# Hybrid block with delta-rule branch, decayed-score branch and feed-forward layer

A Trainium2 kernel in Tile, and a series of changes to it. Each change is traced through the code, then its result is given.

In `feature_major` and `token_major`, weights stream from DRAM through raw tiles, are split into high and low parts, and feed three matmuls per product in `mm3`, accumulating in the four `psm` banks. For the first branch, `keys` and `base_inverse` prepare `kf`, `kd`, `mt` and the 32-row diagonal blocks of `rt`; each `double_blocks` call then completes eight of the 32 matrices in `rt`. The loop over `g2` runs `recurrence` for two heads at a time, gates the result with `zz`, turns it into the `og` pair and, from the second trip on, puts the projection of the group before into `acc`. Later parts compute the second branch, mix both and run the feed-forward layer. Semaphores are generated from the tile accesses, so what the code itself settles is the order in which tiles of one tag claim a limited number of slots.

## The inputs

The reference program's inputs, by name, type and shape:

~~~text
x: float32 [1, 512, 1024]
norm_mix_pre: float32 [1, 1024]
norm_mix_post: float32 [1, 1024]
norm_mlp_pre: float32 [1, 1024]
norm_mlp_post: float32 [1, 1024]
w_in: float32 [1, 1024, 14352]
conv_a: float32 [1, 4, 4096]
a_log: float32 [1, 8]
dt_bias: float32 [1, 8]
norm_a: float32 [1, 256]
norm_b: float32 [1, 2048]
w_br_a: float32 [1, 2048, 1024]
w_br_b: float32 [1, 2048, 1024]
w_out: float32 [1, 1024, 1024]
w_up: float32 [1, 1024, 4096]
w_down: float32 [1, 4096, 1024]
~~~

## The kernel

This version passes the check below. Parts that the changes do not touch are left out, as marked.

~~~python
import itertools
from contextlib import ExitStack
import numpy as np
import concourse.bass as bass
import concourse.tile as tile
from concourse import mybir
from concourse._compat import with_exitstack
F32 = mybir.dt.float32
F32R = mybir.dt.float32r
I32 = mybir.dt.int32
BF16 = mybir.dt.bfloat16
AF = mybir.ActivationFunctionType
ALU = mybir.AluOpType
PSUM = bass.MemoryType.PSUM
DRAM = bass.MemoryType.DRAM
P = 128
T = 512
D = 1024
EPS = 1e-6
OFF_QA, OFF_KA, OFF_VA, OFF_ZA = 0, 1024, 2048, 4096
OFF_BA = 6144
OFF_QB, OFF_KB, OFF_VB, OFF_GB = 6160, 7184, 8208, 10256
OFF_GA, OFF_GBR = 12304, 13328
DFF = 4096
def shape_constants():
# ... lines 26 to 39 left out
    for h in range(4):
        lg = np.float64(np.log1p(-np.exp2(np.float32(-5.0 - h))).astype(np.float32))
        dec.append(np.where(same | past, np.exp(lg * np.maximum(dist, 0)), 0.0) / 16.0)
    decay = np.stack(dec).astype(np.float32)
    return {
# ... lines 45 to 49 left out
def hybrid_block_kernel(ctx: ExitStack, tc: tile.TileContext, a: dict, out: bass.AP):
# ... lines 51 to 55 left out
    cp = ctx.enter_context(tc.tile_pool(name="cp", bufs=1))
    ring = ctx.enter_context(tc.tile_pool(name="ring", bufs=3))
# ... lines 58 to 61 left out
    act = ctx.enter_context(tc.tile_pool(name="act", bufs=2))
    sm = ctx.enter_context(tc.tile_pool(name="sm", bufs=2))
    seen, passed = (sm.tile([1, 80], F32, tag=f"mark{i}", name="mark", bufs=1) for i in range(2))
    psm = ctx.enter_context(tc.tile_pool(name="psm", bufs=4, space=PSUM))
    psx = ctx.enter_context(tc.tile_pool(name="psx", bufs=4, space=PSUM))
    dr = ctx.enter_context(tc.tile_pool(name="dr", bufs=2, space=DRAM))
    def mm3(ps, lhs, rhs, first, last):
        lh, ll = lhs
        rh, rl = rhs
        nc.tensor.matmul(ps, lh, rh, start=first, stop=False)
        nc.tensor.matmul(ps, lh, rl, start=False, stop=False)
        return nc.tensor.matmul(ps, ll, rh, start=False, stop=last)
    def weights(src, k0, nk, c0, ncols, keep=None, paced=True):
        n = nk * ncols
        i = next(loads)
        pool, tag = raw_pools[i % len(raw_pools)]
        raw = pool.tile([P, 1024], F32, tag=tag, name="raw", bufs=2)
        load = nc.sync.dma_start(
            raw[:, :n].rearrange("p (k c) -> p k c", k=nk),
            src[k0 * P : (k0 + nk) * P, c0 : c0 + ncols].rearrange("(k p) c -> p k c", p=P),
        )
        copies, adds = trickle.pop(0) if paced and i >= 13 and trickle else ([], [])
        with tc.issue_after(load.ins):
            for copy in copies:
                copy()
        wts = split_weights(raw, n, nk, keep, 200 if i >= 6 else 0)
        for pair in adds:
            k = next(marks)
            nc.scalar.copy(seen[:, k : k + 1], wts[0][0:1, 0, 0:1])
            mark = nc.gpsimd.tensor_copy(passed[:, k : k + 1], seen[:, k : k + 1])
            with tc.issue_after(mark.ins):
                accumulate(*pair)
        return wts
    def accumulate(dst, src):
        tc.keep_in_program_order(nc.gpsimd.dma_start(dst, src, accum_op=ALU.add))
    def split_weights(raw, n, nk, keep=None, ahead=200):
        if keep is None:
            hi = ring.tile([P, 1024], F32R, tag="whi", name="whi")
            lo = ring.tile([P, 1024], F32R, tag="wlo", name="wlo")
        else:
            hi, lo = keep
        with tc.high_priority(ahead):
            nc.scalar.copy(hi[:, :n], raw[:, :n])
            nc.vector.tensor_tensor(lo[:, :n], raw[:, :n], hi[:, :n], ALU.subtract)
# ... lines 106 to 109 left out
    class BlockSums:
        def __init__(self, src, c1, c2, tag, krow0=0):
            def block(kh, c):
                rows = slice((krow0 + 4 * kh) * P, (krow0 + 4 * kh + 4) * P)
                return src[rows, c : c + 512].rearrange("(k p) c -> p k c", p=P)
            self.w12, self.first = block(0, c2), [block(0, c1), block(0, c1), block(1, c2), block(1, c1)]
            self.t = [dr.tile([P, 4, 512], F32, tag=f"{tag}{i}", name="sums", bufs=1) for i in range(4)]
        def copies(self):
            def copy(i, k):
                nc.sync.dma_start(self.t[i][:, k : k + 2, :], self.first[i][:, k : k + 2, :])
            return [lambda i=i, k=k: copy(i, k) for i in (2, 1, 3, 0) for k in (0, 2)]
        def adds(self):
            for i, k in itertools.product((2, 0, 1, 3), (0, 2)):
                src = (self.w12, self.t[2], self.w12, self.t[1])[i]
                yield self.t[i][:, k : k + 2, :], src[:, k : k + 2, :]
        def weights(self, i, ks, keep=None):
            return block_weights(self.t[i - 1][:, 2 * ks : 2 * ks + 2, :], keep)
    def block_weights(block, keep=None):
        n = next(loads)
        pool, tag = raw_pools[n % len(raw_pools)]
        raw = pool.tile([P, 1024], F32, tag=tag, name="raw", bufs=2)
        nc.sync.dma_start(raw.rearrange("p (k c) -> p k c", k=2), block)
        return split_weights(raw, 1024, 2, keep)
    def seven(src, c1, c2, sums, product, temp, out, krow0=0):
        def bank(pool):
            if pool is psx:
                return [psx.tile([P, T], F32, tag="dl", name="dl", bufs=3) for _ in range(2)]
            return [psm.tile([P, T], F32, tag="mm", name="mm") for _ in range(2)]
        def plain(pss, x, kh, c, first):
            for ks in range(2):
                product(pss, x, ks, weights(src, krow0 + 4 * kh + 2 * ks, 2, c, 512, paced=False), first)
        def summed(pss, x, i, first):
            for ks in range(2):
                product(pss, x, ks, sums.weights(i, ks), first)
# ... lines 144 to 168 left out
    def seven_rows(src, c1, c2, sums, product, temp, acc, done, keeps, krow0):
        def bank(pool, tag, bufs):
            return [pool.tile([P, T], F32, tag=tag, name=tag, bufs=bufs) for _ in range(2)]
        def plain(pss, x, kh, c, first):
            for ks in range(2):
                product(pss, x, ks, weights(src, krow0 + 4 * kh + 2 * ks, 2, c, 512, paced=False), first)
        def summed(pss, x, i, first):
            for ks in range(2):
                product(pss, x, ks, sums.weights(i, ks), first)
        def row_by_row(pss, x, i, first, then):
            wts = [sums.weights(i, ks, next(keeps)) for ks in range(2)]
            for t in range(2):
                for ks in range(2):
                    product(pss, x, ks, wts[ks], first, [t])
                then(t)
        def add(th, ch, u, op, rows=range(2)):
            for t in rows:
                dst = acc(2 * th + t, ch)
                nc.vector.tensor_tensor(dst, dst, u[t], op)
        p1, u2 = temp("p1"), temp("u2")
        a = bank(psx, "dl", 3)
        plain(a, "11", 0, c1, True)
        with tc.high_priority(400):
            for t in range(2):
                nc.scalar.copy(p1[t], a[t])
        b = bank(psm, "mm", 4)
        summed(b, "s2", 2, True)
        with tc.high_priority(400):
            for t in range(2):
                nc.vector.tensor_tensor(u2[t], p1[t], b[t], ALU.add)
        c = bank(psm, "mm", 4)
        summed(c, "s1", 1, True)
        with tc.high_priority(400):
            add(1, 1, c, ALU.add)
        add(0, 1, u2, ALU.subtract)
        plain(a, "12", 1, c1, False)
        add(0, 0, a, ALU.add)
        plain(c, "s4", 1, c2, False)
        for t in range(2):
            add(0, 1, c, ALU.add, [t])
            done(t, (0, 1))
        add(1, 1, u2, ALU.subtract)
        add(1, 0, u2, ALU.add)
        d = bank(psx, "dl", 3)
        def right(t):
            with tc.high_priority(400):
                add(1, 1, d, ALU.subtract, [t])
        def left(t):
            with tc.high_priority(100):
                add(1, 0, d, ALU.add, [t])
            done(2 + t, (1, 0))
        row_by_row(d, "s3", 3, True, right)
        row_by_row(d, "22", 4, False, left)
    def row_product(quarters):
        pinned = [False]
        def product(pss, x, ks, wts, first, rows=range(2)):
            wh, wl = wts
            xh, xl = quarters[x]
            for t in rows:
                tt = slice(t * P, (t + 1) * P)
                for kk in range(2):
                    k = 2 * ks + kk
                    lhs, rhs = (xh[:, k, tt], xl[:, k, tt]), (wh[:, kk, :], wl[:, kk, :])
                    for i in range(3):
                        m = nc.tensor.matmul(
                            pss[t], lhs[i // 2], rhs[i % 2],
                            start=first and k + i == 0, stop=k + i == 5, skip_group_check=not first,
                        )
                        if pinned[0]:
                            tc.keep_in_program_order(m)
                        pinned[0] = True
        return product
    steps = []
    def feature_major(src, xs, c0, ncols, kts, krow0=0, paced=True):
        nf = ncols // P
        pss = [psm.tile([P, xs[0].shape[2]], F32, tag="mm", name="mm") for _ in range(nf)]
        step = 1024 // ncols
        for k0 in range(0, kts, step):
            wh, wl = weights(src, krow0 + k0, step, c0, ncols, paced=paced)
            for f in range(nf):
                fs = slice(f * P, (f + 1) * P)
                for kk in range(step):
                    kt = k0 + kk
                    done = mm3(
                        pss[f],
                        (wh[:, kk, fs], wl[:, kk, fs]),
                        (xs[0][:, kt, :], xs[1][:, kt, :]),
                        kt == 0,
                        kt == kts - 1,
                    )
            steps.append(done)
        return pss
    def token_major(src, lhs, c0, kts, krow0=0):
        pss = [psm.tile([P, T], F32, tag="mm", name="mm") for _ in range(4)]
        for k0 in range(0, kts, 2):
            wh, wl = weights(src, krow0 + k0, 2, c0, 512)
            for t in range(4):
                tt = slice(t * P, (t + 1) * P)
                for kk in range(2):
                    kt = k0 + kk
                    mm3(
                        pss[t],
                        [x[:, tt] for x in lhs(kt)],
                        (wh[:, kk, :], wl[:, kk, :]),
                        kt == 0,
                        kt == kts - 1,
                    )
        return pss
    def x_tile(kt):
        return [x[:, kt, :] for x in xs]
    def rsqrt(xv, n, name):
        yi = sm.tile([P, n], I32, tag=f"rs_i{n}", name="rs_i")
        y = sm.tile([P, n], F32, tag=f"rs_{name}", name="rs_y")
        t = sm.tile([P, n], F32, tag=f"rs_t{n}", name="rs_t")
# ... lines 283 to 289 left out
    def split_from(ps, hi, lo, scale):
        done = nc.scalar.activation(hi, ps, AF.Copy, scale=scale)
        nc.vector.scalar_tensor_tensor(lo, ps, scale, hi, ALU.mult, ALU.subtract)
        return done
    cmat = cp.tile([P, 3 * P], F32, name="cmat")
    ident, tri = cmat[:, 0:P], cmat[:, P : 2 * P]
    ab = cp.tile([P, 16], F32, name="ab")
    ones = cp.tile([P, P], F32, name="ones")
    nc.vector.memset(ones, 1.0)
    later = cp.tile([P, P], F32R, name="later")
    vecs = cp.tile([P, 18], F32, name="vecs")
    convw = cp.tile([P, P], F32, name="convw")
    na, nb = vecs[:, 0:2], vecs[:, 2:18]
    def transpose(ps, src):
        nc.tensor.transpose(ps, src, ident)
    xs = [act.tile([P, 8, T], F32R, tag="actT", name="actT") for _ in range(2)]
    acc = cp.tile([P, 8, T], F32, name="acc")
    eg = cp.tile([P, 4, 8], F32, name="eg")
    neg_eg = cp.tile([P, 4, 8], F32, name="neg_eg")
    egl = cp.tile([P, 4, 8], F32, name="egl")
    beta = cp.tile([P, 4, 8], F32, name="beta")
    ghi = cp.tile([P, 4, 8], F32, name="ghi")
    glo = cp.tile([P, 4, 8], F32, name="glo")
    def root(v):
        n = v.shape[1]
        y = sm.tile([P, n], F32, tag=f"nr_y{n}", name="nr_y")
        nc.scalar.activation(y, v, AF.Sqrt)
        nc.vector.reciprocal(y, y)
        t = sm.tile([P, n], F32, tag=f"nr_t{n}", name="nr_t")
# ... lines 319 to 322 left out
    def rows_to_features(xn, t, dst):
        tt = slice(t * P, (t + 1) * P)
        for half in range(2):
            ps = psx.tile([P, 4, P], F32, tag="dl", name="tr", bufs=3)
# ... lines 327 to 332 left out
    with tc.tile_pool(name="xp", bufs=2) as xp:
        one = xp.tile([1, P], F32, name="one", bufs=1)
        nc.vector.memset(one, 1.0)
        warm = xp.tile([P, T], BF16, name="warm", bufs=1)
        nc.vector.memset(warm, 0.0)
        first = xp.tile([1, 1], F32, name="first", bufs=1)
        nc.scalar.activation(first, one[:, 0:1], AF.Sqrt)
        nc.scalar.dma_start(ident, a["c_mat"][:, 0:P])
        wm_in = xp.tile([8, P], F32, name="wm_in", bufs=1)
        nc.scalar.dma_start(wm_in, a["norm_mix_pre"][0].rearrange("(k c) -> k c", c=P))
        pw = psx.tile([P, T], F32, tag="dl", name="dl", bufs=3)
        for _ in range(16):
            nc.tensor.matmul(pw, warm[:, 0:P], warm, start=True, stop=True)
        xts = [xp.tile([P, D], F32, tag="x", name="x", bufs=4) for _ in range(4)]
        wba = xp.tile([P, 8, 16], F32, name="wba", bufs=1)
        def normed(pair):
            for i in range(2):
                x = xts[2 * pair + i]
                junk = xp.tile([P, D], BF16, tag="junk", name="junk")
                v = xp.tile([P, 1], F32, tag="xv", name="xv")
# ... lines 353 to 362 left out
        def key_weights(k2):
            return weights(w_in, 2 * k2, 2, OFF_KA, 512)
        def load_rows(pair):
            for t in (2 * pair, 2 * pair + 1):
                nc.sync.dma_start(xts[t], x_d[t * P : (t + 1) * P, :])
# ... lines 368 to 370 left out
        vecs_in = xp.tile([P, P], F32, name="vecs_in")
# ... lines 372 to 374 left out
        conv_in = xp.tile([P, P], F32, name="conv_in")
# ... lines 376 to 378 left out
        wcol = xp.tile([P, 8], F32, name="wcol", bufs=1)
        pv = psx.tile([P, 4, P], F32, tag="dl", name="tr", bufs=3)
        nc.tensor.transpose(pv[:, 0, 0:8], wm_in, ident[0:8, 0:8])
        nc.vector.tensor_copy(wcol, pv[:, 0, 0:8])
        pba = psx.tile([P, 4, P], F32, tag="tr", name="pba", bufs=1).rearrange("p c n -> p (c n)")[0:32, :]
        pk0 = [psm.tile([P, T], F32, tag="mm", name="mm") for _ in range(4)]
        def token_features(pair):
            tt = slice(2 * pair * P, (2 * pair + 2) * P)
            done = []
            for k2 in range(4):
                ps = psx.tile([P, 2, 256], F32, tag="dl", name="tr", bufs=3)
# ... lines 390 to 421 left out
        wba2 = xp.tile([P, 8, 32], F32R, name="wba2", bufs=1)
# ... lines 423 to 428 left out
        pv = psx.tile([P, 4, P], F32, tag="dl", name="tr", bufs=3)
# ... lines 430 to 439 left out
        baT = xp.tile([32, T], F32, tag="baT", name="baT")
        nc.scalar.copy(baT, pba)
        pb = psx.tile([P, 4, P], F32, tag="dl", name="tr", bufs=3)
        for c in range(4):
            nc.tensor.transpose(pb[:, c, 0:32], baT[:, c * P : (c + 1) * P], ident[0:32, 0:32])
        ba = xp.tile([P, 4, 16], F32, tag="ba", name="ba")
# ... lines 446 to 450 left out
        z = xp.tile([P, 4, 8], F32, tag="sp_z", name="sp_z")
        dt_b = ab[:, 8:16].unsqueeze(1).to_broadcast([P, 4, 8])
        nc.vector.tensor_tensor(z, ba[:, :, 8:16], dt_b, ALU.add)
        e = xp.tile([P, 4, 8], F32, tag="sp_e", name="sp_e")
        nc.vector.scalar_tensor_tensor(e, z, -1.0, z, ALU.mult, ALU.max)
        nc.scalar.activation(e, e, AF.Exp, scale=-1.0)
        u = xp.tile([P, 4, 8], F32, tag="sp_u", name="sp_u")
        nc.vector.tensor_scalar(u, e, 1.0, None, ALU.add)
        lnu = xp.tile([P, 4, 8], F32, tag="sp_l", name="sp_l")
        nc.scalar.activation(lnu, u, AF.Ln)
        um1 = xp.tile([P, 4, 8], F32, tag="sp_m", name="sp_m")
# ... lines 462 to 466 left out
        ea = xp.tile([P, 8], F32, tag="sp_a", name="sp_a")
        tc.keep_in_program_order(nc.scalar.activation(ea, ab[:, 0:8], AF.Exp))
        g = xp.tile([P, 4, 8], F32, tag="sp_g", name="sp_g")
# ... lines 470 to 472 left out
        ghr = xp.tile([P, 4, 8], F32R, tag="sp_h", name="sp_h")
# ... lines 474 to 476 left out
        pg = psx.tile([P, 4, P], F32, tag="tr", name="tr", bufs=1)
# ... lines 478 to 485 left out
        first_keys(3, key_weights(3), [0, 1])
    def silu_rows(pss, zz):
        for t in range(4):
            th = zz[:, t, :]
            nc.scalar.activation(th, pss[t], AF.Tanh, scale=0.5)
            nc.vector.scalar_tensor_tensor(th, th, 1.0, pss[t], ALU.add, ALU.mult)
    def gate_rows(zz, o_t):
        for t in range(4):
            for ap, rs, cs in o_t(t):
                nc.vector.scalar_tensor_tensor(ap, ap, rs, zz[:, t, cs], ALU.mult, ALU.mult)
    def gated_features(o_t, norms):
        og = [act.tile([P, 4, T], F32R, tag="og", name="og") for _ in range(2)]
        for f in range(4):
            ps = psx.tile([P, 4, P], F32, tag="tr", name="tr", bufs=1)
            for t in range(4):
                transpose(ps[:, t, :], o_t.feature(t, f))
            split_from(ps.rearrange("p t c -> p (t c)"), og[0][:, f, :], og[1][:, f, :], norms(f))
        return og
    def branch_partial(w, og, krow0, paced=True):
        for half in range(2):
            yield half, feature_major(w, og, half * 512, 512, 4, krow0, paced)
    class Rows:
        def __init__(self, rows, feature):
            self.rows, self.feature = rows, feature
        def __call__(self, t):
            return self.rows(t)
    def conv_silu(ps, ch, dst, pool):
        raw = padded[next(convs) % 2]
        y = pool.tile([P, T], F32, tag="c_y", name="c_y", bufs=2)
        th = raw[:, 3 : T + 3]
        nc.scalar.copy(raw[:, 3 : T + 3], ps)
        def tap(j):
            return convw[:, j * 32 + ch : j * 32 + ch + 1]
# ... lines 519 to 526 left out
    def to_tokens(src):
        pt = psx.tile([P, 4, P], F32, tag="tr", name="tr", bufs=1)
        for c in range(4):
            transpose(pt[:, c, :], src[:, c * P : (c + 1) * P])
        return pt
    def sum_squares(pt, dst, junk):
        for c in range(4):
            nc.scalar.activation(junk[:, 0:P], pt[:, c, :], AF.Square, accum_out=dst[:, c : c + 1])
    def decays(h, pool, tag="dt", bufs=1):
        pd = psx.tile([P, T], F32, tag="dl", name="dl", bufs=3)
        for src in (ghi, glo):
            tg = pool.tile([P, 4, P], F32R, tag="tg", name="tg", bufs=2)
# ... lines 539 to 541 left out
        dt = pool.tile([P, 4, P], F32, tag=tag, name="dt", bufs=bufs)
        nc.scalar.activation(dt, pd.rearrange("p (c n) -> p c n", c=4), AF.Exp)
        return dt
    def ya_partial(g2, og):
        for half, pss in branch_partial(w_br[0], og, 4 * g2, g2 < 3):
            for f in range(4):
                dst = acc[:, half * 4 + f, :]
                if g2 == 0:
                    nc.scalar.copy(dst, pss[f])
                else:
                    added = nc.vector.tensor_tensor(dst, dst, pss[f], ALU.add)
        return added if g2 else None
    with tc.tile_pool(name="pa", bufs=1) as pa:
        kf = pa.tile([P, 8, T], F32, name="kf")
        kd = pa.tile([P, 32, P], F32, name="kd")
        rt = pa.tile([P, 32, P], F32, name="rt")
        rinv = pa.tile([P, 32], F32, name="rinv")
        br = pa.tile([P, 32], F32, name="br")
        mt = acc.rearrange("p k t -> p (k t)").rearrange("p (n c) -> p n c", c=P)
        nc.gpsimd.memset(rt, 0.0)
        dt_d = dr.tile([8, P, 4, P], F32, tag="dt", name="dt_d", bufs=1)
        def keys(g4, pool, pss=None):
            ssk = pool.tile([P, 16], F32, tag="ssk", name="ssk")
            ns = slice(16 * g4, 16 * g4 + 16)
            pss = pss or feature_major(w_in, xs, OFF_KA + g4 * 512, 512, 8)
            for i in range(4):
                h = 4 * g4 + i
                conv_silu(pss[i], 8 + h, kf[:, h, :], pool)
                pt = to_tokens(kf[:, h, :])
                junk = pool.tile([P, 256], BF16, tag="junk", name="junk")
                sum_squares(pt, ssk[:, 4 * i : 4 * i + 4], junk)
                nc.scalar.copy(kd[:, 4 * h : 4 * h + 4, :], pt)
            nc.vector.tensor_scalar(ssk, ssk, EPS, None, ALU.add)
            r = rsqrt(ssk, 16, "k")
            beta_g = beta[:, :, 4 * g4 : 4 * g4 + 4].transpose([0, 2, 1])
            nc.vector.tensor_tensor(
                br[:, ns].rearrange("p (h c) -> p h c", h=4), beta_g, r.rearrange("p (h c) -> p h c", h=4), ALU.mult
            )
            nc.vector.tensor_tensor(br[:, ns], br[:, ns], r, ALU.mult)
            nc.vector.tensor_tensor(rinv[:, ns], r, ssk, ALU.mult)
            for i in range(4):
                h = 4 * g4 + i
                dt = decays(h, pool, "st", 2)
                pk = psx.tile([P, 4, P], F32, tag="dl", name="dl", bufs=3)
                for c in range(4):
                    kc = kf[:, h, c * P : (c + 1) * P]
                    nc.tensor.matmul(pk[:, c, :], kc, kc, start=True, stop=True)
                for c in range(4):
                    n = 4 * h + c
                    nc.vector.scalar_tensor_tensor(
                        mt[:, n, :], pk[:, c, :], br[:, n : n + 1], dt[:, c, :], ALU.mult, ALU.mult
                    )
                k4 = kd[:, 4 * h : 4 * h + 4, :]
                nc.vector.tensor_tensor(k4, k4, dt[:, :, P - 1 : P].to_broadcast([P, 4, P]), ALU.mult)
                nc.scalar.dma_start(dt_d[h], dt)
        def base_inverse(pool):
            scr_m, scr_r, scr_t = (dr.tile([4, 32, 1024], F32, tag=f"scr{i}", name="scr", bufs=1) for i in range(3))
            for b in range(4):
                bs = slice(32 * b, 32 * b + 32)
                nc.gpsimd.dma_start(scr_m[b].rearrange("n (m c) -> m n c", m=32), mt[bs, :, bs])
            mrb = act.tile([P, 2, 1024], F32, tag="og", name="mrb")
            mb, rb = mrb[:, 0, :], mrb[:, 1, :]
            nc.gpsimd.memset(rb, 0.0)
            nc.gpsimd.memset(rb[:, 0:1024:33], 1.0)
            nc.gpsimd.dma_start(mb, scr_m.rearrange("b n e -> (b n) e"))
            tmp = pool.tile([P, 256], F32, tag="vn", name="tmp")
            mb3 = mb.rearrange("p (m c) -> p m c", m=32)
            rb3 = rb.rearrange("p (c i) -> p c i", c=32)
            for j in range(31):
                nr, ni = 31 - j, j + 1
                t3 = tmp[:, : nr * ni].rearrange("p (c i) -> p c i", c=nr)
                nc.vector.tensor_tensor(
                    t3,
                    mb3[:, j, j + 1 : 32].unsqueeze(2).to_broadcast([P, nr, ni]),
                    rb3[:, j, 0:ni].unsqueeze(1).to_broadcast([P, nr, ni]),
                    ALU.mult,
                )
                nc.vector.tensor_tensor(rb3[:, j + 1 : 32, 0:ni], rb3[:, j + 1 : 32, 0:ni], t3, ALU.subtract)
            nc.vector.tensor_copy(mb3, rb3.transpose([0, 2, 1]))
            nc.gpsimd.dma_start(scr_t.rearrange("b n e -> (b n) e"), mb)
            nc.gpsimd.dma_start(scr_r.rearrange("b n e -> (b n) e"), rb)
            for b in range(4):
                bs = slice(32 * b, 32 * b + 32)
                nc.gpsimd.dma_start(rt[bs, :, bs], scr_t[b].rearrange("n (m c) -> m n c", m=32))
            return scr_r
        def double_blocks(pool, scr_r, m0):
            rn = pool.tile([P, 8, 64], F32, tag="tg", name="rn", bufs=2)
            nc.gpsimd.memset(rn, 0.0)
            for b in range(3):
                bs = slice(32 * b, 32 * b + 32)
                cs = slice(32 * (b % 2), 32 * (b % 2) + 32)
                nc.gpsimd.dma_start(
                    rn[bs, :, cs], scr_r[b, m0 : m0 + 8].rearrange("n (m c) -> m n c", m=32)
                )
            def bank(w):
                ps = psx.tile([P, T], F32, tag="dl", name="dl", bufs=3)
                return ps[:, : 8 * w].rearrange("p (n c) -> p n c", n=8)
            pairs = [(slice(b, b + 32), slice(b + 32, b + 64)) for b in (0, 64)]
            ns = slice(m0, m0 + 8)
            y = pool.tile([P, 8, 64], F32, tag="dt", name="y")
            p1 = bank(32)
            for n in range(8):
                for lo, hi in pairs:
                    nc.tensor.matmul(p1[hi, n, :], mt[lo, m0 + n, hi], rn[lo, n, 0:32], start=True, stop=True)
            for lo, hi in pairs:
                nc.vector.tensor_copy(y[hi, :, 0:32], p1[hi])
            p2 = bank(32)
            mid = slice(32, 64)
            for n in range(8):
                for lo, hi in pairs:
                    nc.tensor.matmul(p2[lo, n, :], y[hi, n, 0:32], rt[hi, m0 + n, hi], start=True, stop=True)
                nc.tensor.matmul(p2[mid, n, :], rt[mid, m0 + n, mid], y[mid, n, 0:32], start=True, stop=True)
            for lo, hi in pairs:
                nc.vector.tensor_scalar(rt[lo, ns, hi], p2[lo], -1.0, None, ALU.mult)
            hi = slice(32, 64)
            nc.vector.tensor_scalar(rn[hi, :, 0:32], p2[hi], -1.0, None, ALU.mult)
            lo, hi = slice(0, 64), slice(64, 128)
            p3 = bank(64)
            for n in range(8):
                nc.tensor.matmul(p3[hi, n, :], mt[lo, m0 + n, hi], rn[lo, n, :], start=True, stop=True)
            nc.vector.tensor_copy(y[hi], p3[hi])
            p4 = bank(64)
            for n in range(8):
                nc.tensor.matmul(p4[lo, n, :], y[hi, n, :], rt[hi, m0 + n, hi], start=True, stop=True)
            nc.vector.tensor_scalar(rt[lo, ns, hi], p4[lo], -1.0, None, ALU.mult)
        def values(g2, pool):
            h0 = 2 * g2
            vt = pool.tile([P, 2, 4, 256], F32, tag="vt", name="vt", bufs=2)
            pss = feature_major(w_in, xs, OFF_VA + h0 * 256, 512, 8)
            for f in range(4):
                hh, half = f // 2, f % 2
                pt = to_tokens(conv_silu(pss[f], 16 + 2 * h0 + f, None, pool))
                nc.vector.tensor_tensor(
                    vt[:, hh, :, half * P : (half + 1) * P],
                    pt,
                    rinv[:, 4 * (h0 + hh) : 4 * (h0 + hh) + 4].unsqueeze(2).to_broadcast([P, 4, P]),
                    ALU.mult,
                )
            return vt
        def queries(g2, vt, pool):
            h0 = 2 * g2
            qf = pool.tile([P, 2, T], F32, tag="qf", name="qf", bufs=2)
            at = pool.tile([P, 8, P], F32, tag="at", name="at")
            ssq = pool.tile([P, 8], F32, tag="ssq", name="ssq", bufs=2)
            pss = feature_major(w_in, xs, OFF_QA + h0 * P, 256, 8)
            for hh in range(2):
                h = h0 + hh
                conv_silu(pss[hh], h, qf[:, hh, :], pool)
                junk = pool.tile([P, 256], BF16, tag="junk", name="junk")
                sum_squares(to_tokens(qf[:, hh, :]), ssq[:, 4 * hh : 4 * hh + 4], junk)
                dt = pool.tile([P, 4, P], F32, tag="dt", name="dt")
                nc.gpsimd.dma_start(dt, dt_d[h])
                pk = psx.tile([P, 4, P], F32, tag="dl", name="dl", bufs=3)
                for c in range(4):
                    cs = slice(c * P, (c + 1) * P)
                    nc.tensor.matmul(pk[:, c, :], kf[:, h, cs], qf[:, hh, cs], start=True, stop=True)
                nc.vector.tensor_tensor(at[:, 4 * hh : 4 * hh + 4, :], pk, dt, ALU.mult)
            nc.gpsimd.affine_select(
                at, at, pattern=[[0, 8], [1, P]], compare_op=ALU.is_ge, fill=0.0, base=0, channel_multiplier=-1
            )
            nc.vector.tensor_scalar(ssq, ssq, EPS, None, ALU.add)
            rq = pool.tile([P, 8], F32, tag="rq", name="rq", bufs=2)
            nc.vector.tensor_scalar(rq, rsqrt(ssq, 8, "q"), float(P) ** -0.5, None, ALU.mult)
            return vt, qf, at, rq
        def recurrence(g2, vq, pool):
            vt, qf, at, rq = vq
            h0 = 2 * g2
            sso = pool.tile([P, 8], F32, tag="sso", name="sso")
            state = None
            def bank():
                return psx.tile([P, 2, 256], F32, tag="dl", name="dl", bufs=3)
            for c in range(4):
                cs = slice(c * P, (c + 1) * P)
                nn = [4 * (h0 + hh) + c for hh in range(2)]
                vx = vt[:, :, c, :]
                if c:
                    ks = bank()
                    for hh in range(2):
                        nc.tensor.matmul(ks[:, hh, :], kf[:, h0 + hh, cs], state[:, hh, :], start=True, stop=True)
                    for hh in range(2):
                        nc.vector.scalar_tensor_tensor(
                            vx[:, hh, :], ks[:, hh, :], neg_eg[:, c, h0 + hh : h0 + hh + 1], vx[:, hh, :],
                            ALU.mult, ALU.add,
                        )
                px = bank()
                for hh in range(2):
                    nc.tensor.matmul(px[:, hh, :], rt[:, nn[hh], :], vx[:, hh, :], start=True, stop=True)
                vn = pool.tile([P, 2, 256], F32, tag="vn", name="vn")
                for hh in range(2):
                    nc.scalar.activation(vn[:, hh, :], px[:, hh, :], AF.Copy, scale=br[:, nn[hh] : nn[hh] + 1])
                prev = state
                if c < 3:
                    pc = bank()
                    for hh in range(2):
                        nc.tensor.matmul(pc[:, hh, :], kd[:, nn[hh], :], vn[:, hh, :], start=True, stop=True)
                    state = pool.tile([P, 2, 256], F32, tag="st", name="st", bufs=2)
                    if c:
                        for hh in range(2):
                            nc.vector.scalar_tensor_tensor(
                                state[:, hh, :], prev[:, hh, :], egl[:, c, h0 + hh : h0 + hh + 1], pc[:, hh, :],
                                ALU.mult, ALU.add,
                            )
                    else:
                        nc.vector.tensor_copy(state, pc)
                if c:
                    qs = bank()
                    for hh in range(2):
                        nc.tensor.matmul(qs[:, hh, :], qf[:, hh, cs], prev[:, hh, :], start=True, stop=True)
                    for hh in range(2):
                        nc.scalar.activation(
                            vx[:, hh, :], qs[:, hh, :], AF.Copy, scale=eg[:, c, h0 + hh : h0 + hh + 1]
                        )
                po = bank()
                for hh in range(2):
                    nc.tensor.matmul(po[:, hh, :], at[:, 4 * hh + c, :], vn[:, hh, :], start=True, stop=True)
                if c:
                    nc.vector.tensor_tensor(vx, vx, po, ALU.add)
                else:
                    nc.vector.tensor_copy(vx, po)
                for hh in range(2):
                    junk = sm.tile([P, 416], BF16, tag="junk", name="junk", bufs=1)[:, :256]
# ... lines 763 to 765 left out
            v = pool.tile([P, 8], F32, tag="ov", name="ov")
# ... lines 767 to 769 left out
            rstd = pool.tile([P, 8], F32, tag="rstd", name="rstd", bufs=2)
            nc.vector.scalar_tensor_tensor(rstd, rsqrt(v, 8, "o"), 0.5, rq, ALU.mult, ALU.mult)
            return Rows(
                lambda t: [
                    (vt[:, hh, t, :], rstd[:, hh * 4 + t : hh * 4 + t + 1], slice(hh * 256, hh * 256 + 256))
                    for hh in range(2)
                ],
                lambda t, f: vt[:, f // 2, t, (f % 2) * P : (f % 2 + 1) * P],
            )
        def gate_values(g2, pool):
            pss = token_major(w_in, x_tile, OFF_ZA + g2 * 512, 8)
            if g2:
                zz = pool.tile([P, 4, T], F32, tag="zz", name="zz")
            else:
                zz = act.tile([P, 4, T], F32, tag="og", name="zz")
            silu_rows(pss, zz)
            return zz
        vg_sums = [BlockSums(w_in, OFF_VB + h * 512, OFF_GB + h * 512, f"vg{h}") for h in range(4)]
        copies = [copy for sums in vg_sums for copy in sums.copies()]
        adds = [pair for sums in vg_sums for pair in sums.adds()]
        trickle.extend(([copy], []) for copy in copies[:10])
        trickle.extend((copies[k : k + 2], []) for k in range(10, 32, 2))
        trickle.append(([], []))
        trickle.extend(([], [pair]) for pair in adds[:24])
        with tc.tile_pool(name="pa2", bufs=1) as pa2:
            padded = [pa2.tile([P, T + 27], F32, name=f"c_raw{i}") for i in range(2)]
            convs = itertools.count()
            for raw in padded:
                nc.gpsimd.memset(raw[:, 0:3], 0.0)
            keys(0, pa2, pk0)
            keys(1, pa2)
            scr = base_inverse(pa2)
            vq = queries(0, values(0, pa2), pa2)
            zz = [gate_values(g2, pa2) for g2 in range(2)]
            vt = values(1, pa2)
            with tc.issue_after(steps[-3].ins):
                double_blocks(pa2, scr, 0)
            og = None
            for g2 in range(4):
                rows = recurrence(g2, vq, pa2)
                if g2 == 0:
                    double_blocks(pa2, scr, 8)
                if g2 < 3:
                    vq = queries(g2 + 1, vt if g2 == 0 else values(g2 + 1, pa2), pa2)
                if g2 == 0:
                    double_blocks(pa2, scr, 16)
                    double_blocks(pa2, scr, 24)
                if g2 > 1:
                    zz.append(gate_values(g2, pa2))
                gate_rows(zz[g2], rows)
                if g2:
                    ya_partial(g2 - 1, og)
                og = gated_features(rows, lambda f: na[:, f % 2 : f % 2 + 1])
        prev = og
    with tc.tile_pool(name="pb", bufs=1) as pb_:
        rope = pb_.tile([P, 2, T], F32, name="rope")
# ... lines 826 to 841 left out
        ya_d = dr.tile([P, 8, T], F32, tag="ya", name="ya_d", bufs=1)
        def tmp(name):
            return pb_.tile([P, T], F32, tag="tm", name=name, bufs=8)
        def quarter(kh, th):
            return [x[:, 4 * kh : 4 * kh + 4, 256 * th : 256 * th + 256] for x in xs]
        quarters = {"11": quarter(0, 0), "12": quarter(1, 0), "22": quarter(1, 1)}
        def feature_sums():
            full = [pb_.tile([P, 2, 4, 256], F32, tag=f"vr{i}", name="full") for i in range(2)]
# ... lines 850 to 857 left out
            for i, a in enumerate((a22, a11, a21, a12)):
                s = pb_.tile([P, 2, 4, 256], F32R, tag=f"xs{i}", name="xsum")
# ... lines 860 to 862 left out
        def values_and_gates(sums, c1, c2, g, out1, out2):
            def out(th, ch, ps, u=None, op=None):
                for t in range(2):
                    row = 2 * th + t
                    if ch:
                        nc.vector.tensor_tensor(g[:, row, :], ps[t], u[t], op)
                        out2(row)
                    elif u is None:
                        out1(row, ps[t])
                    else:
                        nc.vector.tensor_tensor(u[t], ps[t], u[t], op)
                        out1(row, u[t])
# ... lines 875 to 886 left out
        def scores(h, between=lambda: None):
            dec = pb_.tile([P, T], F32, tag="dec", name="dec")
            nc.gpsimd.dma_start(dec, a["c_decay"][h])
            qs, ks = (pb_.tile([P, 2, 2, T], F32R, tag=nm, name=nm) for nm in ("qr", "kr"))
# ... lines 891 to 895 left out
            for i in range(4):
                t0 = min(i * P, 256)
                n = T - t0
                ps = psx.tile([P, T], F32, tag="dl", name="dl", bufs=3)
# ... lines 900 to 910 left out
                sh, sl = (pb_.tile([P, n2], F32R, tag=f"s{i}{j}", name="s") for j in range(2))
# ... lines 912 to 915 left out
        def outputs(h, scs):
            vs = [pb_.tile([P, 4, T], F32R, tag=f"vr{i}", name="vr") for i in range(2)]
            gs = pb_.tile([P, 4, T], F32, tag="kr", name="gs")
            def value(t, p):
                nc.scalar.copy(vs[0][:, t, :], p)
                nc.vector.tensor_tensor(vs[1][:, t, :], p, vs[0][:, t, :], ALU.subtract)
            def gate(t):
                g = gs[:, t, :]
                th = tmp("g_t")
                nc.scalar.activation(th, g, AF.Tanh, scale=0.5)
                nc.vector.scalar_tensor_tensor(g, th, 1.0, g, ALU.add, ALU.mult)
            values_and_gates(vg_sums[h], OFF_VB + h * 512, OFF_GB + h * 512, gs, value, gate)
            o = pb_.tile([P, 4, T], F32, tag="qr", name="o")
            ss = pb_.tile([P, 4], F32, tag="oss", name="oss")
            for j in range(4):
                ps = psx.tile([P, T], F32, tag="dl", name="dl", bufs=3)
# ... lines 932 to 942 left out
            v = pb_.tile([P, 4], F32, tag="ov", name="ov")
            nc.vector.tensor_scalar(v, ss, 1.0 / 512, EPS, ALU.mult, ALU.add)
            rstd = pb_.tile([P, 4], F32, tag="rstd", name="rstd")
# ... lines 946 to 951 left out
        def gate_product(off, half):
            return feature_major(w_in, xs, off + half * 512, 512, 8)
        turned = [prev]
        def turn(h, rows):
            turned[0] = gated_features(rows, lambda f: nb[:, 4 * h + f : 4 * h + f + 1])
        for h in range(4):
# ... lines 958 to 983 left out
        for half in range(2):
            ya.append(pb_.tile([P, 4, T], F32, tag=f"xs{2 + half}", name="ya"))
            nc.gpsimd.dma_start(ya[half], ya_d[:, half * 4 : half * 4 + 4, :])
        for half in range(2):
# ... lines 988 to 991 left out
            tbt = pb_.tile([P, 4, T], F32, tag=f"xs{half}", name="tb")
# ... lines 993 to 1000 left out
        mix = [act.tile([P, 8, T], F32R, tag="actT", name="actT") for _ in range(2)]
# ... lines 1002 to 1010 left out
    with tc.tile_pool(name="pm", bufs=1) as pm:
        def broadcast_row(vec, tag):
            w = pm.tile([P, D], F32, tag=tag, name=tag)
            nc.gpsimd.dma_start(w, vec.partition_broadcast(P))
            return w
        def features(tag):
            w = pm.tile([P, 2, 4, 256], F32R, tag=tag, name="fsum")
            return [w[:, 0], w[:, 1]]
# ... lines 1019 to 1021 left out
        x2_d = dr.tile([4, P, D], F32, tag="x2", name="x2_d", bufs=1)
        hn = [pm.tile([P, 8, T], F32R, tag=f"hn{i}", name="hn") for i in range(2)]
        def row_tiles(src, lhs, krow0, keeps, done):
            kept = {}
            for tiles in ((0, 1), (2,), (3,)):
                pss = [[psm.tile([P, T], F32, tag="mm", name="mm") for _ in range(2)] for _ in tiles]
                def product(i, half, kt):
                    wh, wl = kept[kt]
                    xh, xl = lhs(kt)
                    tt = slice(tiles[i] * P, (tiles[i] + 1) * P)
                    hs = slice(half * 512, half * 512 + 512)
                    mm3(pss[i][half], (xh[:, tt], xl[:, tt]), (wh[:, 0, hs], wl[:, 0, hs]), kt == 0, kt == 7)
# ... lines 1034 to 1048 left out
        def norm_halves(parts, order=(0, 1)):
            ss = sm.tile([P, 2], F32, tag="nh_s", name="nh_s")
            v = sm.tile([P, 2], F32, tag="nh_v", name="nh_v")
            for half in order:
                p, then = parts[half]
                junk = pm.tile([P, 512], BF16, tag="junk", name="junk", bufs=2)
# ... lines 1055 to 1060 left out
        def add_normed(x, parts, w, fw, order=(0, 1)):
            def weigh(half):
                nc.vector.tensor_tensor(fw[:, hss[half]], parts[half], w[:, hss[half]], ALU.mult)
            y = norm_halves([(p, weigh) for p in parts], order)
            for half in range(2):
                xh = x[:, hss[half]]
                nc.vector.scalar_tensor_tensor(xh, fw[:, hss[half]], y, xh, ALU.mult, ALU.add)
        for t in range(4):
            nc.gpsimd.dma_start(x2[:, t, :], x_d[t * P : (t + 1) * P, :])
        def keep_pair(w):
            w = w.rearrange("p k t -> p (k t)")
            return w[:, 0:1024], w[:, 1024:2048]
        keeps = [None] * 3
        keeps += [keep_pair(act.tile([P, 4, T], F32R, tag="og", name="keep")) for _ in range(2)]
        keeps += [keep_pair(pm.tile([P, 4, T], F32R, tag=f"fs{i}", name="keep")) for i in range(3)]
        def mix_done(t, ps):
            xn = pm.tile([P, D], F32, tag="ym", name="fw", bufs=2)
# ... lines 1078 to 1093 left out
        def ff_up(grp):
            fr = [pm.tile([P, 4, T], F32, tag=f"fr{half}", name="fr") for half in range(2)]
            q11 = act.tile([P, 2, 4, 256], F32R, tag="og", name="q11")
            q1 = act.tile([P, 2, 4, T], F32R, tag="actT", name="q1")
# ... lines 1098 to 1131 left out
        def pair_of(name):
            pair = pm.tile([P, 2, T], F32, tag="ym", name=name, bufs=2)
            return [pair[:, i, :] for i in range(2)]
# ... lines 1135 to 1155 left out
        xr = pm.tile([P, 4, D], F32, tag="hn0", name="xr")
        fws = act.tile([P, 2, D], F32, tag="og", name="fws")
        spare = pm.tile([P, 8, T], F32R, tag="hn1", name="keep")
        spare = [spare[:, 4 * i : 4 * i + 4, :] for i in range(2)]
        spare += [pm.tile([P, 4, T], F32R, tag=f"fr{i}", name="keep") for i in range(2)]
        for t in range(4):
            nc.gpsimd.dma_start(xr[:, t, :], x2_d[t])
        def ff_done(t, order):
            add_normed(xr[:, t, :], [facc[:, t, hs] for hs in hss], wpost, fws[:, t % 2, :], order)
            for half in range(2):
                eng = nc.scalar if half else nc.sync
                eng.dma_start(out[0, t * P : (t + 1) * P, hss[half]], xr[:, t, hss[half]])
# ... lines 1168 to 1172 left out
_INS = [
# ... lines 1174 to 1176 left out
def kernel(**inputs):
# ... lines 1178 to 1183 left out
    for name, v in given.items():
        arrays[f"in_{name}_dram"] = v
        aps[name] = nc.dram_tensor(
            f"in_{name}_dram", v.shape, mybir.dt.from_np(v.dtype), kind="ExternalInput"
        ).ap()
    out = nc.dram_tensor("out_0_dram", (1, T, D), F32, kind="ExternalOutput").ap()
# ... lines 1190 to 1194 left out
~~~

## The check

Each version is built for the chip and then run in the instruction-level simulator with its race detector on. The run must end, and the outputs must be finite and agree with the reference within bounds. A version can fail by a data race (a PSUM bank conflict among them), a semaphore race, a deadlock, NaN or inf, wrong values, a read of memory that it has not written, or a refusal by the build. The simulator fills memory that was never written with NaN and refuses most reads of bytes that still belong to an earlier tile. Tile gives a tile its slot at its first write; tiles of one tag take their slots in the order in which the code first writes them, while other ready work may be reordered; a deadlock over slots is found when the kernel is built.

## Change 1, to the kernel above

~~~diff
--- before.py
+++ after.py
@@ -70,7 +70,7 @@
         rh, rl = rhs
         nc.tensor.matmul(ps, lh, rh, start=first, stop=False)
         nc.tensor.matmul(ps, lh, rl, start=False, stop=False)
-        return nc.tensor.matmul(ps, ll, rh, start=False, stop=last)
+        nc.tensor.matmul(ps, ll, rh, start=False, stop=last)
     def weights(src, k0, nk, c0, ncols, keep=None, paced=True):
         n = nk * ncols
         i = next(loads)
@@ -238,7 +238,6 @@
                             tc.keep_in_program_order(m)
                         pinned[0] = True
         return product
-    steps = []
     def feature_major(src, xs, c0, ncols, kts, krow0=0, paced=True):
         nf = ncols // P
         pss = [psm.tile([P, xs[0].shape[2]], F32, tag="mm", name="mm") for _ in range(nf)]
@@ -249,14 +248,13 @@
                 fs = slice(f * P, (f + 1) * P)
                 for kk in range(step):
                     kt = k0 + kk
-                    done = mm3(
+                    mm3(
                         pss[f],
                         (wh[:, kk, fs], wl[:, kk, fs]),
                         (xs[0][:, kt, :], xs[1][:, kt, :]),
                         kt == 0,
                         kt == kts - 1,
                     )
-            steps.append(done)
         return pss
     def token_major(src, lhs, c0, kts, krow0=0):
         pss = [psm.tile([P, T], F32, tag="mm", name="mm") for _ in range(4)]
@@ -625,7 +623,7 @@
                 nc.gpsimd.dma_start(rt[bs, :, bs], scr_t[b].rearrange("n (m c) -> m n c", m=32))
             return scr_r
         def double_blocks(pool, scr_r, m0):
-            rn = pool.tile([P, 8, 64], F32, tag="tg", name="rn", bufs=2)
+            rn = pool.tile([P, 8, 64], F32, tag="qf", name="rn", bufs=2)
             nc.gpsimd.memset(rn, 0.0)
             for b in range(3):
                 bs = slice(32 * b, 32 * b + 32)
@@ -664,7 +662,7 @@
             for n in range(8):
                 nc.tensor.matmul(p4[lo, n, :], y[hi, n, :], rt[hi, m0 + n, hi], start=True, stop=True)
             nc.vector.tensor_scalar(rt[lo, ns, hi], p4[lo], -1.0, None, ALU.mult)
-        def values(g2, pool):
+        def values_queries(g2, pool):
             h0 = 2 * g2
             vt = pool.tile([P, 2, 4, 256], F32, tag="vt", name="vt", bufs=2)
             pss = feature_major(w_in, xs, OFF_VA + h0 * 256, 512, 8)
@@ -677,9 +675,6 @@
                     rinv[:, 4 * (h0 + hh) : 4 * (h0 + hh) + 4].unsqueeze(2).to_broadcast([P, 4, P]),
                     ALU.mult,
                 )
-            return vt
-        def queries(g2, vt, pool):
-            h0 = 2 * g2
             qf = pool.tile([P, 2, T], F32, tag="qf", name="qf", bufs=2)
             at = pool.tile([P, 8, P], F32, tag="at", name="at")
             ssq = pool.tile([P, 8], F32, tag="ssq", name="ssq", bufs=2)
@@ -778,10 +773,7 @@
             )
         def gate_values(g2, pool):
             pss = token_major(w_in, x_tile, OFF_ZA + g2 * 512, 8)
-            if g2:
-                zz = pool.tile([P, 4, T], F32, tag="zz", name="zz")
-            else:
-                zz = act.tile([P, 4, T], F32, tag="og", name="zz")
+            zz = pool.tile([P, 4, T], F32, tag="zz", name="zz")
             silu_rows(pss, zz)
             return zz
         vg_sums = [BlockSums(w_in, OFF_VB + h * 512, OFF_GB + h * 512, f"vg{h}") for h in range(4)]
@@ -799,24 +791,23 @@
             keys(0, pa2, pk0)
             keys(1, pa2)
             scr = base_inverse(pa2)
-            vq = queries(0, values(0, pa2), pa2)
-            zz = [gate_values(g2, pa2) for g2 in range(2)]
-            vt = values(1, pa2)
-            with tc.issue_after(steps[-3].ins):
-                double_blocks(pa2, scr, 0)
+            vq = values_queries(0, pa2)
+            zz = gate_values(0, pa2)
+            later_vq = values_queries(1, pa2)
+            double_blocks(pa2, scr, 0)
             og = None
             for g2 in range(4):
                 rows = recurrence(g2, vq, pa2)
                 if g2 == 0:
                     double_blocks(pa2, scr, 8)
                 if g2 < 3:
-                    vq = queries(g2 + 1, vt if g2 == 0 else values(g2 + 1, pa2), pa2)
-                if g2 == 0:
+                    vq = values_queries(g2 + 1, pa2)
+                if g2 == 1:
                     double_blocks(pa2, scr, 16)
                     double_blocks(pa2, scr, 24)
-                if g2 > 1:
-                    zz.append(gate_values(g2, pa2))
-                gate_rows(zz[g2], rows)
+                if g2:
+                    zz = gate_values(g2, pa2)
+                gate_rows(zz, rows)
                 if g2:
                     ya_partial(g2 - 1, og)
                 og = gated_features(rows, lambda f: na[:, f % 2 : f % 2 + 1])
~~~

The change merges `values` and `queries` into `values_queries`, drops `steps` and its `issue_after`, moves `rn` to tag `qf`, keeps every `zz` in one slot, and reorders the calls. Two things are to be checked: whether the `qf` slots free in time for `rn` in `double_blocks(pa2, scr, 0)`, and whether the one `at` slot is free when the second `values_queries` call writes it.

`later_vq = values_queries(1, pa2)` writes the second `qf` tile. Its result is never used, so this `qf` is read only inside the call, last by the `pk` matmuls of `hh` = 1, which need another of the three `dl` banks and not the `at` write. That slot frees, and the first `rn` takes it beside the `qf` of group 0.

`at` has one slot, held by group 0 until the `po` matmuls of `recurrence` in trip 0. The second call's `nc.vector.tensor_tensor(at[:, 4 * hh : 4 * hh + 4, :], pk, dt, ALU.mult)` waits for it, so the `dt` of `hh` = 0 keeps the only `dt` slot. Next in that tag stand the `dt` of `hh` = 1 and then `y` of `double_blocks(pa2, scr, 0)`.

Without `y`, that block cannot finish `rt` 0 to 7. `recurrence` needs `rt[:, nn[hh], :]` for `vn`, and `po` needs `vn`, so `at` stays held. The circle is `dt`, `at`, `recurrence`, `rt`, `y`, `dt`. The first `rn` also stays live, so the next `rn` finds both `qf` slots taken.

Verdict: it deadlocks.

Result: the version deadlocked.

~~~text
DeadlockException: Deadlock detected!
Tile dt_1961 (needed by I-1962, InstDMACopy from kernel.py::688) is waiting for a slot of tag 'dt' (without tag= or offset=, a tile's tag is its name) of pool 'pa2' (bufs=1); all of that tag's slots are held by dt_1935.
Tile at_1850 (needed by I-1942, InstTensorTensor from kernel.py::693) is waiting for a slot of tag 'at' (without tag= or offset=, a tile's tag is its name) of pool 'pa2' (bufs=1); all of that tag's slots are held by at_1392.
Tile rn_2184 (needed by I-2185, InstMemset from kernel.py::627) is waiting for a slot of tag 'qf' of pool 'pa2' (bufs=2); all of that tag's slots are held by qf_1391, rn_1987.
[cut]
~~~

## Change 2, to the kernel above

~~~diff
--- before.py
+++ after.py
@@ -70,7 +70,7 @@
         rh, rl = rhs
         nc.tensor.matmul(ps, lh, rh, start=first, stop=False)
         nc.tensor.matmul(ps, lh, rl, start=False, stop=False)
-        return nc.tensor.matmul(ps, ll, rh, start=False, stop=last)
+        nc.tensor.matmul(ps, ll, rh, start=False, stop=last)
     def weights(src, k0, nk, c0, ncols, keep=None, paced=True):
         n = nk * ncols
         i = next(loads)
@@ -238,7 +238,6 @@
                             tc.keep_in_program_order(m)
                         pinned[0] = True
         return product
-    steps = []
     def feature_major(src, xs, c0, ncols, kts, krow0=0, paced=True):
         nf = ncols // P
         pss = [psm.tile([P, xs[0].shape[2]], F32, tag="mm", name="mm") for _ in range(nf)]
@@ -249,14 +248,13 @@
                 fs = slice(f * P, (f + 1) * P)
                 for kk in range(step):
                     kt = k0 + kk
-                    done = mm3(
+                    mm3(
                         pss[f],
                         (wh[:, kk, fs], wl[:, kk, fs]),
                         (xs[0][:, kt, :], xs[1][:, kt, :]),
                         kt == 0,
                         kt == kts - 1,
                     )
-            steps.append(done)
         return pss
     def token_major(src, lhs, c0, kts, krow0=0):
         pss = [psm.tile([P, T], F32, tag="mm", name="mm") for _ in range(4)]
@@ -664,7 +662,7 @@
             for n in range(8):
                 nc.tensor.matmul(p4[lo, n, :], y[hi, n, :], rt[hi, m0 + n, hi], start=True, stop=True)
             nc.vector.tensor_scalar(rt[lo, ns, hi], p4[lo], -1.0, None, ALU.mult)
-        def values(g2, pool):
+        def values_queries(g2, pool):
             h0 = 2 * g2
             vt = pool.tile([P, 2, 4, 256], F32, tag="vt", name="vt", bufs=2)
             pss = feature_major(w_in, xs, OFF_VA + h0 * 256, 512, 8)
@@ -677,9 +675,6 @@
                     rinv[:, 4 * (h0 + hh) : 4 * (h0 + hh) + 4].unsqueeze(2).to_broadcast([P, 4, P]),
                     ALU.mult,
                 )
-            return vt
-        def queries(g2, vt, pool):
-            h0 = 2 * g2
             qf = pool.tile([P, 2, T], F32, tag="qf", name="qf", bufs=2)
             at = pool.tile([P, 8, P], F32, tag="at", name="at")
             ssq = pool.tile([P, 8], F32, tag="ssq", name="ssq", bufs=2)
@@ -778,10 +773,7 @@
             )
         def gate_values(g2, pool):
             pss = token_major(w_in, x_tile, OFF_ZA + g2 * 512, 8)
-            if g2:
-                zz = pool.tile([P, 4, T], F32, tag="zz", name="zz")
-            else:
-                zz = act.tile([P, 4, T], F32, tag="og", name="zz")
+            zz = pool.tile([P, 4, T], F32, tag="zz", name="zz")
             silu_rows(pss, zz)
             return zz
         vg_sums = [BlockSums(w_in, OFF_VB + h * 512, OFF_GB + h * 512, f"vg{h}") for h in range(4)]
@@ -799,24 +791,24 @@
             keys(0, pa2, pk0)
             keys(1, pa2)
             scr = base_inverse(pa2)
-            vq = queries(0, values(0, pa2), pa2)
-            zz = [gate_values(g2, pa2) for g2 in range(2)]
-            vt = values(1, pa2)
-            with tc.issue_after(steps[-3].ins):
-                double_blocks(pa2, scr, 0)
+            vq = values_queries(0, pa2)
+            zz = gate_values(0, pa2)
+            later_vq = values_queries(1, pa2)
+            double_blocks(pa2, scr, 0)
             og = None
             for g2 in range(4):
                 rows = recurrence(g2, vq, pa2)
                 if g2 == 0:
                     double_blocks(pa2, scr, 8)
-                if g2 < 3:
-                    vq = queries(g2 + 1, vt if g2 == 0 else values(g2 + 1, pa2), pa2)
+                    vq = later_vq
+                elif g2 < 3:
+                    vq = values_queries(g2 + 1, pa2)
                 if g2 == 0:
                     double_blocks(pa2, scr, 16)
                     double_blocks(pa2, scr, 24)
-                if g2 > 1:
-                    zz.append(gate_values(g2, pa2))
-                gate_rows(zz[g2], rows)
+                if g2:
+                    zz = gate_values(g2, pa2)
+                gate_rows(zz, rows)
                 if g2:
                     ya_partial(g2 - 1, og)
                 og = gated_features(rows, lambda f: na[:, f % 2 : f % 2 + 1])
~~~

The change merges `values` and `queries` into `values_queries`, calls it for group 1 before `recurrence(0)` and keeps that result in `later_vq`, drops `steps`, and puts every `zz` under one tag. Two things are to be checked: whether each `zz` is last read before the next is first written, and whether `at` and `dt` free their slots without waiting on work queued behind them.

`zz = gate_values(0, pa2)` fills the one `zz` slot before the loop, and `gate_rows(zz, rows)` reads it in trip 0. Each later `zz` is written under `if g2:` one trip after its predecessor's `gate_rows`, which needs only its own `rows` and `zz`. The `zz` tiles therefore form no circle among themselves.

`at` and `dt` have one slot each. Group 0's `at` is read by the `po` matmuls of `recurrence(g2, vq, pa2)` in trip 0. The early `values_queries(1, pa2)` loads the `dt` of `hh` = 0 and must multiply it into a new `at`, which waits for those reads. Behind this `dt` stand the `dt` of `hh` = 1 and then `y = pool.tile([P, 8, 64], F32, tag="dt", name="y")` of the first `double_blocks`.

The trip 0 `po` needs `vn`, which comes from `rt[:, nn[hh], :]`, entries 0 to 7, completed by that `double_blocks` through `y`. So `dt` waits for `at`, `at` for `recurrence`, `recurrence` for `y`, and `y` for `dt`. The `rn` tiles of blocks 0 and 8 keep both `tg` slots, and the third gets none.

Verdict: it deadlocks.

Result: the version deadlocked.

~~~text
DeadlockException: Deadlock detected!
Tile rn_2257 (needed by I-2258, InstMemset from kernel.py::627) is waiting for a slot of tag 'tg' of pool 'pa2' (bufs=2); all of that tag's slots are held by rn_1987, rn_2184.
Tile dt_1961 (needed by I-1962, InstDMACopy from kernel.py::688) is waiting for a slot of tag 'dt' (without tag= or offset=, a tile's tag is its name) of pool 'pa2' (bufs=1); all of that tag's slots are held by dt_1935.
Tile at_1850 (needed by I-1942, InstTensorTensor from kernel.py::693) is waiting for a slot of tag 'at' (without tag= or offset=, a tile's tag is its name) of pool 'pa2' (bufs=1); all of that tag's slots are held by at_1392.
[cut]
~~~

## Change 3, to the kernel above

~~~diff
--- before.py
+++ after.py
@@ -625,7 +625,7 @@
                 nc.gpsimd.dma_start(rt[bs, :, bs], scr_t[b].rearrange("n (m c) -> m n c", m=32))
             return scr_r
         def double_blocks(pool, scr_r, m0):
-            rn = pool.tile([P, 8, 64], F32, tag="tg", name="rn", bufs=2)
+            rn = pool.tile([P, 8, 64], F32, tag="qf", name="rn", bufs=2)
             nc.gpsimd.memset(rn, 0.0)
             for b in range(3):
                 bs = slice(32 * b, 32 * b + 32)
~~~

The change allocates `rn` in `double_blocks` under tag `qf`, which the query tiles use, instead of tag `tg`, with two buffers as before. Two things are to be checked: whether every `qf` tile and `rn` finds a slot whose earlier tile can be released first, and whether `rn`, with its shape and type, fits the slots of tag `qf`.

Tag `qf` has two slots, claimed in this order: `qf` of group 0, `rn` for blocks 0 and 8, `qf` of group 1, `rn` for 16 and 24, `qf` of groups 2 and 3. A `qf` ends in its group's `recurrence`; an `rn` ends at the `p3` matmuls of its own call. Block 0's matmuls follow `steps[-3]`, a step of `values(1, pa2)`, whose `mm` banks are free once `silu_rows` has emptied them into `zz` tiles of two separate tags. So `rn` 0 ends beside `qf` 0, `rn` 8 follows, and `qf` 1 enters after `rn` 8 or `recurrence` 0. While `qf` 1 lives, `rn` 16 and 24 pass through the other slot.

Each `rn` also needs `y` of tag `dt`. Those for 0 and 8 precede group 1's `dt` tiles; those for 16 and 24 follow them, and these are released once `at` is free after `recurrence` 0.

`qf` is `[P, 2, T]` in `F32`, 4096 bytes per partition; `rn` is `[P, 8, 64]`, 2048 bytes of the same type. It fits, and `nc.gpsimd.memset(rn, 0.0)` writes all of it before any read.

Verdict: it passes the check.

Result: the version passed the check.

## Change 4, on top of change 3

~~~diff
--- before.py
+++ after.py
@@ -70,7 +70,7 @@
         rh, rl = rhs
         nc.tensor.matmul(ps, lh, rh, start=first, stop=False)
         nc.tensor.matmul(ps, lh, rl, start=False, stop=False)
-        return nc.tensor.matmul(ps, ll, rh, start=False, stop=last)
+        nc.tensor.matmul(ps, ll, rh, start=False, stop=last)
     def weights(src, k0, nk, c0, ncols, keep=None, paced=True):
         n = nk * ncols
         i = next(loads)
@@ -238,7 +238,6 @@
                             tc.keep_in_program_order(m)
                         pinned[0] = True
         return product
-    steps = []
     def feature_major(src, xs, c0, ncols, kts, krow0=0, paced=True):
         nf = ncols // P
         pss = [psm.tile([P, xs[0].shape[2]], F32, tag="mm", name="mm") for _ in range(nf)]
@@ -249,14 +248,13 @@
                 fs = slice(f * P, (f + 1) * P)
                 for kk in range(step):
                     kt = k0 + kk
-                    done = mm3(
+                    mm3(
                         pss[f],
                         (wh[:, kk, fs], wl[:, kk, fs]),
                         (xs[0][:, kt, :], xs[1][:, kt, :]),
                         kt == 0,
                         kt == kts - 1,
                     )
-            steps.append(done)
         return pss
     def token_major(src, lhs, c0, kts, krow0=0):
         pss = [psm.tile([P, T], F32, tag="mm", name="mm") for _ in range(4)]
@@ -664,7 +662,7 @@
             for n in range(8):
                 nc.tensor.matmul(p4[lo, n, :], y[hi, n, :], rt[hi, m0 + n, hi], start=True, stop=True)
             nc.vector.tensor_scalar(rt[lo, ns, hi], p4[lo], -1.0, None, ALU.mult)
-        def values(g2, pool):
+        def values_queries(g2, pool):
             h0 = 2 * g2
             vt = pool.tile([P, 2, 4, 256], F32, tag="vt", name="vt", bufs=2)
             pss = feature_major(w_in, xs, OFF_VA + h0 * 256, 512, 8)
@@ -677,9 +675,6 @@
                     rinv[:, 4 * (h0 + hh) : 4 * (h0 + hh) + 4].unsqueeze(2).to_broadcast([P, 4, P]),
                     ALU.mult,
                 )
-            return vt
-        def queries(g2, vt, pool):
-            h0 = 2 * g2
             qf = pool.tile([P, 2, T], F32, tag="qf", name="qf", bufs=2)
             at = pool.tile([P, 8, P], F32, tag="at", name="at")
             ssq = pool.tile([P, 8], F32, tag="ssq", name="ssq", bufs=2)
@@ -778,10 +773,7 @@
             )
         def gate_values(g2, pool):
             pss = token_major(w_in, x_tile, OFF_ZA + g2 * 512, 8)
-            if g2:
-                zz = pool.tile([P, 4, T], F32, tag="zz", name="zz")
-            else:
-                zz = act.tile([P, 4, T], F32, tag="og", name="zz")
+            zz = pool.tile([P, 4, T], F32, tag="zz", name="zz")
             silu_rows(pss, zz)
             return zz
         vg_sums = [BlockSums(w_in, OFF_VB + h * 512, OFF_GB + h * 512, f"vg{h}") for h in range(4)]
@@ -799,24 +791,22 @@
             keys(0, pa2, pk0)
             keys(1, pa2)
             scr = base_inverse(pa2)
-            vq = queries(0, values(0, pa2), pa2)
-            zz = [gate_values(g2, pa2) for g2 in range(2)]
-            vt = values(1, pa2)
-            with tc.issue_after(steps[-3].ins):
-                double_blocks(pa2, scr, 0)
+            vq = values_queries(0, pa2)
+            zz = gate_values(0, pa2)
+            double_blocks(pa2, scr, 0)
             og = None
             for g2 in range(4):
                 rows = recurrence(g2, vq, pa2)
                 if g2 == 0:
                     double_blocks(pa2, scr, 8)
                 if g2 < 3:
-                    vq = queries(g2 + 1, vt if g2 == 0 else values(g2 + 1, pa2), pa2)
-                if g2 == 0:
+                    vq = values_queries(g2 + 1, pa2)
+                if g2 == 1:
                     double_blocks(pa2, scr, 16)
                     double_blocks(pa2, scr, 24)
-                if g2 > 1:
-                    zz.append(gate_values(g2, pa2))
-                gate_rows(zz[g2], rows)
+                if g2:
+                    zz = gate_values(g2, pa2)
+                gate_rows(zz, rows)
                 if g2:
                     ya_partial(g2 - 1, og)
                 og = gated_features(rows, lambda f: na[:, f % 2 : f % 2 + 1])
~~~

The change merges `values` and `queries`, drops `steps` and its `issue_after`, gives all `zz` tiles one slot, computes each later gate inside the loop, and moves the last two `double_blocks` calls to `g2 == 1`. Two things are to be checked: whether `rt` is complete for each group before `recurrence` reads it, and whether tiles of tags `qf`, `dt` and `zz` get slots without a cyclic wait.

`recurrence` reads `rt[:, nn[hh], :]` with `nn` from `8 * g2` to `8 * g2 + 7`, and one `double_blocks` call completes the eight entries from `m0`. Entry group 0 is done before the loop, 8 in trip 0 after `recurrence` 0, and 16 and 24 in trip 1. Each call stands ahead of the `recurrence` that reads its entries. `mt`, which the calls read, lies in `acc`; the two calls of trip 1 also stand ahead of `ya_partial(g2 - 1, og)` in that trip, the first code in the loop that overwrites `acc`.

The two `qf` slots serve, in order, `qf` 0, `rn` 0, `rn` 8, `qf` 1, `qf` 2, `rn` 16, `rn` 24, `qf` 3. While `qf` 2 is live, `rn` 16 takes the slot that `qf` 1 leaves after `recurrence` 1, which needs only entries 8 to 15.

In the one `dt` slot, `y` for 0 and 8 precede group 1's `dt`, and group 2's `dt` precede `y` for 16 and 24. Group 2's are released once `at` 1 is free, again after `recurrence` 1. Each `zz` is written one trip after the previous `gate_rows`, which needs neither the new `zz` nor its `psm` banks. Every wait points to earlier code.

Verdict: it passes the check.

Result: the version passed the check.

## Change 5, on top of change 4

~~~diff
--- before.py
+++ after.py
@@ -773,7 +773,10 @@
             )
         def gate_values(g2, pool):
             pss = token_major(w_in, x_tile, OFF_ZA + g2 * 512, 8)
-            zz = pool.tile([P, 4, T], F32, tag="zz", name="zz")
+            if g2:
+                zz = pool.tile([P, 4, T], F32, tag="zz", name="zz")
+            else:
+                zz = act.tile([P, 4, T], F32, tag="og", name="zz")
             silu_rows(pss, zz)
             return zz
         vg_sums = [BlockSums(w_in, OFF_VB + h * 512, OFF_GB + h * 512, f"vg{h}") for h in range(4)]
~~~

The change allocates the first group's `zz` from pool `act` under tag `og`, and leaves the later groups' `zz` in the pool passed to `gate_values`. Two things are to be checked: whether `mrb` and that `zz` are last read before the `og` tiles of `gated_features` need their slots, and whether `gate_rows` reads the `zz` of its own group throughout the loop.

Tag `og` of pool `act` has two slots of 8192 bytes: `mrb` is `[P, 2, 1024]`, and `zz` and the `og` tiles are `[P, 4, T]`. `mrb` takes one slot and the first `zz` the other, with no wait, so `silu_rows` empties its `psm` banks at once. `mrb` is last read by the two DMAs of `mb` and `rb` into `scr_t` and `scr_r`, inside `base_inverse`. The first `zz` is last read by `gate_rows(zz, rows)` in trip 0, which touches no `og` tile.

`gated_features` follows that `gate_rows` in the same trip, so its two tiles get the slots of `mrb` and `zz`. The next pair comes in trip 1, after `ya_partial(g2 - 1, og)` has read the old pair.

The name `zz` is bound by `zz = gate_values(0, pa2)` before trip 0 and rebound under `if g2:` ahead of `gate_rows` in trips 1 to 3. Those three tiles share the one slot of tag `zz`, each written a trip after its predecessor's last read. Every trip reads its own group's gate.

Verdict: it passes the check.

Result: the version passed the check.
